# A change to a kernel

A Trainium2 kernel in raw Bass. Each change is traced through the code before it is run; then its result is given, and at the end why.

## The inputs

From the reference program:

~~~python
D_MODEL = 2048
BATCH = 1
SEQ = 256
DEPTH = 2
DEC_BATCH = 8
DEC_SEQ = 4
PAST_LEN = 1024
PAGE_SIZE = 128
D_A = D_MODEL // 2
A_GROUPS = 8
A_CHUNK = 128
B_HEADS = 8
B_HEAD_DIM = (D_MODEL // 2) // B_HEADS
D_B = B_HEADS * B_HEAD_DIM
MOBA_BLOCK = 256
MOBA_TOPK = 3
Q_BLOCK = 128
D_C = D_MODEL
CONV_W = 31
N_AB = (DEPTH + 1) // 2
N_CONV = DEPTH // 2
EPS = 1e-6
NEG = -1e30
kernel_name = 'hybrid_chunkmlp_moba_conformer_decode_step'
_drawn_inputs = setup_inputs
def setup_inputs(seed: int = 0) -> dict:
    key = jax.random.key(seed)
    ks = jax.random.split(key, 32)
    f = jnp.float32
    n_pages = PAST_LEN // PAGE_SIZE
    n_phys = (DEC_BATCH * n_pages * 5) // 4
    nrm = lambda k, s, sc: jax.random.normal(k, s, f) * sc
    d_ab_in = 3 * D_A + 4 * D_B
    perm = jax.random.permutation(ks[5], n_phys)[:DEC_BATCH * n_pages]
    return {
        'x_prompt': nrm(ks[0], (BATCH, SEQ, D_MODEL), 1.0),
        'x_sample': nrm(ks[1], (DEC_BATCH, DEC_SEQ, D_MODEL), 1.0),
        'cache_b_k': nrm(ks[2], (N_AB, n_phys, PAGE_SIZE, B_HEADS, B_HEAD_DIM), 1.0),
        'cache_b_v': nrm(ks[3], (N_AB, n_phys, PAGE_SIZE, B_HEADS, B_HEAD_DIM), 1.0),
        'state_c_conv': nrm(ks[4], (N_CONV, DEC_BATCH, CONV_W - 1, D_C), 0.5),
        'page_table': perm.reshape(DEC_BATCH, n_pages).astype(jnp.int32),
        'c_prompt': nrm(ks[6], (BATCH, D_MODEL), 1.0),
        'c_sample': nrm(ks[7], (DEC_BATCH, D_MODEL), 1.0),
        'ada_w': nrm(ks[8], (DEPTH, D_MODEL, 3 * D_MODEL), 0.5 * D_MODEL ** -0.5),
        'ada_b': nrm(ks[9], (DEPTH, 3 * D_MODEL), 0.01),
        'norm_g': 1.0 + nrm(ks[10], (DEPTH, D_MODEL), 0.05),
        'ab_w_in': nrm(ks[11], (N_AB, D_MODEL, d_ab_in), D_MODEL ** -0.5),
        'a_ln_g': 1.0 + nrm(ks[12], (N_AB, D_A), 0.05),
        'a_ln_b': nrm(ks[13], (N_AB, D_A), 0.05),
        'a_ws': nrm(ks[14], (N_AB, A_GROUPS, A_CHUNK, A_CHUNK), A_CHUNK ** -0.5),
        'a_bs': 1.0 + nrm(ks[15], (N_AB, A_GROUPS, A_CHUNK), 0.1),
        'ab_w_out': nrm(ks[16], (N_AB, D_A + D_B, D_MODEL), (D_A + D_B) ** -0.5),
        'c_w_in': nrm(ks[17], (N_CONV, D_MODEL, 3 * D_C), D_MODEL ** -0.5),
        'c_conv_w': nrm(ks[18], (N_CONV, CONV_W, D_C), CONV_W ** -0.5),
        'c_conv_b': nrm(ks[19], (N_CONV, D_C), 0.01),
        'c_ln_g': 1.0 + nrm(ks[20], (N_CONV, D_C), 0.05),
        'c_ln_b': nrm(ks[21], (N_CONV, D_C), 0.05),
        'c_w_out': nrm(ks[22], (N_CONV, D_C, D_MODEL), D_C ** -0.5),
        'final_norm_g': 1.0 + nrm(ks[23], (D_MODEL,), 0.05),
    }
def setup_inputs(seed=0):
    import zlib
    import numpy as np
    out = dict(_drawn_inputs(seed))
    spreads = {}
    factors = {'ada_b': 3.653, 'a_bs': 5.728, 'c_conv_b': 8.0, 'c_ln_g': 8.0, 'c_ln_b': 8.0}
    for name, (base, spread) in spreads.items():
        noise = np.random.default_rng([zlib.crc32(name.encode()), seed]).standard_normal(out[name].shape)
        drawn = base * np.exp(spread * noise) if base else spread * noise
        out[name] = __import__('jax').numpy.asarray(drawn.astype(out[name].dtype))
    for name, factor in factors.items():
        out[name] = (out[name] * factor).astype(out[name].dtype)
    return out
~~~

## The kernel

This version passes the check below. Parts that the changes do not touch are left out, as marked.

~~~python
from contextlib import ExitStack
import concourse.bass as bass
from concourse import mybir
F32 = mybir.dt.float32
F32R = mybir.dt.float32r
I32 = mybir.dt.int32
ACT = mybir.ActivationFunctionType
ALU = mybir.AluOpType
AX = mybir.AxisListType
P = 128
D = 2048
KC = D // P
SEQ = 256
NS, DS = 8, 4
SR0 = SEQ
R = SEQ + NS * DS
HEADS, HD = 8, 128
DA = 1024
GC = DA // P
# ... lines 20 to 24 left out
HALO = CW - 1
NC9 = 1 + NS
EPS = 1e-6
# ... lines 28 to 30 left out
PAIRS_QKV, PAIRS_REST, PAIRS_OUT, PAIRS_AB, PAIRS_Z = 12, 16, 8, 16, 8
P_QKV = 0
P_REST = P_QKV + PAIRS_QKV
P_OUT0 = P_REST + PAIRS_REST
P_AB = P_OUT0 + PAIRS_OUT
P_Z = P_AB + PAIRS_AB
P_OUT1 = P_Z + PAIRS_Z
X_QKV = 8
X_K = X_QKV + 6
X_REST = X_K + 8
X_OUT0 = X_REST + 12
X_AB = X_OUT0 + 2
A_QKV, A_REST, A_OUT0, A_AB = 8, 14, 18, 20
TAPROWS = 72
EXPOS = HALO + DS
def trunk(nc, x_prompt, x_sample, cache_k, cache_v, state_conv, page_table, c_prompt, c_sample, ada_w, ada_b,
# ... lines 47 to 65 left out
    with ExitStack() as ctx:
        def sb(name, shape, dt=F32):
            return ctx.enter_context(nc.sbuf_tensor(name, shape, dt))
        def sem(name):
            return ctx.enter_context(nc.semaphore(name))
        XT = sb("XT", [P, KC, R])
        HH = sb("HH", [P, KC, R], F32R)
        HL = sb("HL", [P, KC, R], F32R)
        NACT = 56 * R
        ACTS = sb("ACTS", [P, NACT])
        WRAW = sb("WRAW", [P, 4, 4, 256])
        WHI = sb("WHI", [P, 4, 4, 256], F32R)
        WLO = sb("WLO", [P, 4, 4, 256], F32R)
        XR = sb("XR", [P, 4, 2048])
        CT = sb("CT", [P, KC, 32])
        ADA = sb("ADA", [P, 48, NC9])
        VT = sb("VT", [P, 208])
        IDENT = sb("IDENT", [P, P])
# ... lines 84 to 89 stand in the diff
        RB = SCR[:, 0:R]
        SQ = [SCR[:, R:2 * R], SCR[:, 2 * R:3 * R]]
        ADAS = SCR[:, R:R + 512]
        PTAB = SCR[0:1, R + 512:R + 576].bitcast(I32)
        RZ = SCR[:, 0:2]
# ... lines 95 to 97 left out
        V_FIN = VT[:, 96:112]
        V_ADAB = VT[:, 112:208]
        def A(lo, n, parts=P):
            return ACTS[0:parts, lo:lo + n]
        def chunks(first, n):
            return A(first * R, n * R).rearrange("p (c r) -> p c r", r=R)
        Q, K, V = chunks(0, 8), chunks(8, 8), chunks(16, 8)
# ... lines 105 to 109 left out
        HOFF = KC * (SEQ + HALO + NS * EXPOS)
        HF = A(HOFF, KC * R).rearrange("p (c r) -> p c r", r=R)
        o = 24 * R
        KROW = [A(o, DA), A(o + 1024, DA), A(o + 2048, DA, 32)]
        VROW = [A(o + 3072, DA), A(o + 4096, DA)]
        PMASK = A(o + 5120, 384)
        PP = [A(o + 5504, 384), A(o + 5888, 384)]
        PPT = [A(o + 6272, 384), A(o + 6656, 384)]
# ... lines 118 to 145 left out
        GP = SEQ + HALO + NS * EXPOS
        GLU = A(0, KC * GP).rearrange("p (c n) -> p c n", n=GP)
        Y = HF
        STROW = [A(HOFF, D, 120), A(HOFF + D, D, 120)]
        EX = A(HOFF + KC * R, EXPOS * TAPROWS).rearrange("p (o l) -> p o l", l=TAPROWS)
        Z = XR[:].rearrange("p a n -> p (a n)")[:, 0:KC * R].rearrange("p (c r) -> p c r", r=R)
        YROW = [A(HOFF, D), A(HOFF + D, D), A(HOFF + 2 * D, D, 32)]
# ... lines 153 to 156 left out
        s_ident = sem("identity_built")
# ... lines 158 to 160 left out
        s_pmx, s_kv, s_res, s_res2, ada_part = (sem("pa_max"), sem("kv_stored"), sem("residual_added"),
# ... lines 162 to 165 left out
        cl_rdy, ln_mean, ln_y, ln_r, ln_s, ln_z, f_cpa, f_cpd, s_fin = (sem(n) for n in (
# ... lines 167 to 169 left out
        w_hi, w_lo, w_used = sem("w_hi"), sem("w_lo"), sem("w_used")
        acc_free = sem("acc_free")
        x_rdy = [sem(f"x_rdy{c}") for c in range(4)]
        x_used = sem("x_used")
        ada_cp, ada_tr, ada_done = sem("ada_copied"), sem("ada_turned"), sem("ada_done")
        s_sq, s_sqmm = sem("squares_ready"), sem("squares_summed")
        s_hf, s_hh, s_hl = sem("rows_normalised"), sem("input_hi"), sem("input_lo")
        s_act, s_dve, s_pool = sem("act_chain"), sem("dve_chain"), sem("pool_chain")
        s_stat, s_root = sem("statistic_ready"), sem("root_ready")
# ... lines 179 to 190 left out
        pts_rdy = sem("probs_staged")
        o_row, o_tr, o_cp = sem("o_row"), sem("o_turned"), sem("o_copied")
        g_ws, g_wst, g_wsc, g_act, g_vt, g_mix, g_bs = (sem("ws_masked"), sem("ws_turned"), sem("ws_copied"),
            sem("gate_acts"), sem("va_turned"), sem("mixed"), sem("bs_loaded"))
        st_ld, st_tr, st_cp = sem("state_loaded"), sem("state_turned"), sem("state_copied")
# ... lines 196 to 201 stand in the diff
        OUTS = [0]
        chain_n = {"act": 0, "dve": 0, "pool": 0}
        chain_sem = {"act": s_act, "dve": s_dve, "pool": s_pool}
        def link(eng, who, ins):
            chain_n[who] += 1
            ins.then_inc(chain_sem[who], 1)
            eng.wait_ge(chain_sem[who], chain_n[who])
        def bc(ap, shape):
            return ap.to_broadcast(shape)
        def part(ap):
            return ap.rearrange("p c (s i) -> p c s i", i=DS)
        def store(eng, dst, src):
            eng.dma_start(dst, src).then_inc(s_out, 16)
            OUTS[0] += 1
        def load_w(sp, p, c, w_v, col, first=False, turn=0):
# ... lines 217 to 220 left out
        def load_pair(sp, p, w_v, col, first=False, turn=0):
            for c in range(4):
                load_w(sp, p, c, w_v, col, first, turn)
        def split_hi(act, p, c, first=False):
            act.wait_ge(w_raw[c], 16 * p + 16)
            if not first:
                act.wait_ge(w_used, 4 * (p - 1) + c + 1)
            act.activation(WHI[:, c], WRAW[:, c], ACT.Copy).then_inc(w_hi, 1)
        def split_lo(eng, p, c):
            eng.wait_ge(w_hi, 4 * p + c + 1)
            eng.tensor_tensor(WLO[:, c], WRAW[:, c], WHI[:, c].bitcast(F32), ALU.subtract).then_inc(w_lo, 1)
        def split_hi4(act, p, first=False):
            for c in range(4):
                split_hi(act, p, c, first)
        def split_lo4(eng, p):
            for c in range(4):
                split_lo(eng, p, c)
        def products(pe, p, parity, inputs, first=False, turn=0):
            if not first:
                pe.wait_ge(acc_free, p - 1)
            for c in range(4):
                pe.wait_ge(w_lo, 4 * p + c + 1)
                pe.wait_ge(s_hl, inputs + 4 * c + 4)
                for kk in range(4):
                    k = 4 * ((c + turn) % 4) + kk
                    for n in range(2):
                        out = PS[:, ACC[2 * parity + n], 0:R]
                        whi, wlo = WHI[:, c, kk, n * P:(n + 1) * P], WLO[:, c, kk, n * P:(n + 1) * P]
                        s, e = c == 0 and kk == 0, c == 3 and kk == 3
                        pe.matmul(out, whi, HH[:, k, :], start=s, stop=False)
                        pe.matmul(out, whi, HL[:, k, :], start=False, stop=False)
                        last = pe.matmul(out, wlo, HH[:, k, :], start=False, stop=e)
                last.then_inc(w_used, 1)
        def copy_out(dve, p, parity, n):
            dve.wait_ge(w_used, 4 * p + 4)
            dst = A(n * R, 2 * R) if isinstance(n, int) else ACTS[:, bass.ds(n * R, 2 * R)]
            dve.tensor_copy(dst.rearrange("p (c r) -> p c r", r=R),
                            PS[:, 2 * parity:2 * parity + 2, 0:R]).then_inc(acc_free, 1)
        def add_gated(dve, p, parity, n, seq):
            dve.wait_ge(w_used, 4 * p + 4)
# ... lines 261 to 278 stand in the diff
                    sp.wait_ge(x_used, 4 * (quad - 1) + c + 1)
                for half in range(2):
                    k = 4 * c + 2 * half
                    sp.dma_start(XR[:, c, half * 1024:(half + 1) * 1024].rearrange("p (k n) -> p k n", k=2),
                                 ada_v[layer, :, k:k + 2, bass.ds(col, 512)]).then_inc(x_rdy[c], 16)
# ... lines 284 to 292 left out
        def ada_copy(act, quad, a, first=False):
            act.wait_ge(x_used, 4 * quad + 4)
            if not first:
                act.wait_ge(ada_tr, a)
            act.activation(ADAS, PS[:, M0, :], ACT.Copy).then_inc(ada_cp, 1)
        def ada_turn(pe, a, first=False):
# ... lines 299 to 303 left out
            last.then_inc(ada_tr, 1)
        def ada_reduce(dve, a, b, layer):
            dve.wait_ge(ada_tr, a + 1)
            dst = ADA[:, bass.ds(4 * b, 4), :]
            src = PS[:, M1, :].rearrange("p (m j r) -> p m r j", m=4, j=4)[:, :, 0:NC9, :]
            dve.tensor_reduce(dst, src, AX.X, ALU.add).then_inc(ada_part, 1)
            dve.wait_ge(ada_part, a + 1)
            bias = V_ADAB[:, bass.ds(48 * layer + 4 * b, 4)]
            dve.tensor_tensor(dst, dst, bc(bias.unsqueeze(2), [P, 4, NC9]), ALU.add).then_inc(ada_done, 1)
        def scale_times_gain(dve, layer):
            sc = ADA[:, 16:32, :]
            link(dve, "dve", dve.tensor_scalar(sc, sc, 1.0, None, ALU.add))
            link(dve, "dve", dve.tensor_tensor(sc, sc, bc(V_NORM[:, 16 * layer:16 * layer + 16].unsqueeze(2), [P, 16, NC9]), ALU.mult))
        def squares(act, src, n, base):
            for k in range(n):
                if base + k >= 2:
                    act.wait_ge(s_sqmm, base + k - 1)
                act.activation(SQ[k % 2], src[:, k, :], ACT.Square).then_inc(s_sq, 1)
        def sum_squares(pe, n, base, bank):
            for k in range(n):
                pe.wait_ge(s_sq, base + k + 1)
                pe.matmul(PS[:, bank, 0:R], ONES[:], SQ[k % 2], start=k == 0, stop=k == n - 1).then_inc(s_sqmm, 1)
        def variance_inverse(dve, base, bank, width, stat):
            dve.wait_ge(s_sqmm, base)
            link(dve, "dve", dve.tensor_scalar(RB, PS[:, bank, 0:R], 1.0 / width, EPS, ALU.mult, ALU.add))
            dve.reciprocal(RB, RB).then_inc(s_stat, 1)
        def root(act, n):
            act.wait_ge(s_stat, n)
            act.activation(RB, RB, ACT.Sqrt).then_inc(s_root, 1)
        def normalise(dve, n, base):
            dve.wait_ge(s_root, n)
            xs, hs = part(XT[:, :, SR0:R]), part(HF[:, :, SR0:R])
            link(dve, "dve", dve.tensor_tensor(HF[:, :, SR0:R], XT[:, :, SR0:R],
                                               bc(RB[:, SR0:R].unsqueeze(1), [P, KC, NS * DS]), ALU.mult))
            link(dve, "dve", dve.tensor_tensor(hs, hs, bc(ADA[:, 16:32, 1:NC9].unsqueeze(3), [P, KC, NS, DS]), ALU.mult))
            link(dve, "dve", dve.tensor_tensor(hs, hs, bc(ADA[:, 0:16, 1:NC9].unsqueeze(3), [P, KC, NS, DS]), ALU.add))
            for k in range(KC + 2):
                if k < KC:
                    dve.tensor_tensor(HF[:, k, 0:SEQ], XT[:, k, 0:SEQ], RB[:, 0:SEQ], ALU.mult).then_inc(s_hf, 1)
                if k >= 2:
                    lo_part(dve, HF, k - 2, k - 2, base + k - 2)
        def lo_part(dve, src, k, dst, count):
            dve.wait_ge(s_hh, count + 1)
            dve.tensor_tensor(HL[:, dst, :], src[:, k, :], HH[:, dst, :].bitcast(F32), ALU.subtract).then_inc(s_hl, 1)
        def modulate(act, hf_base, used):
            if used:
                act.wait_ge(w_used, used)
            for k in range(KC):
                act.wait_ge(s_hf, hf_base + k + 1)
                link(act, "act", act.activation(HF[:, k, 0:SEQ], HF[:, k, 0:SEQ], ACT.Identity,
                                                bias=ADA[:, k, 0:1], scale=ADA[:, 16 + k, 0:1]))
                act.activation(HH[:, k, :], HF[:, k, :], ACT.Copy).then_inc(s_hh, 1)
        def start_act(act):
            act.wait_ge(s_cz, 1)
            act.dma_start(CROW[0:1, :], c_prompt).then_inc(s_crow, 16)
            act.dma_start(CROW[1:NC9, :], c_sample).then_inc(s_crow, 16)
# ... lines 360 to 363 left out
            for t, rows in ((norm_g.rearrange("l (k p) -> (l k) p", p=P), 32),
# ... lines 365 to 370 left out
                act.dma_start(VROWS1[at:at + rows, :], t).then_inc(s_vec, 16)
# ... lines 372 to 379 left out
            with act.Fori(4, 6) as a:
                ada_copy(act, a, a)
            act.wait_ge(ada_tr, 6)
            act.wait_ge(s_setup_cp, 4 + KC)
            squares(act, XT, KC, 0)
            act.wait_ge(s_sqmm, KC)
            act.dma_start(PTAB, page_table.rearrange("(a s) t -> a (s t)", a=1)).then_inc(s_ptab, 16)
            with act.Fori(6, 8) as a:
                ada_copy(act, a, a)
            root(act, 1)
# ... lines 390 to 396 stand in the diff
            last.then_inc(s_setup_pe, 1)
            pe.wait_ge(s_vec, 9 * 16)
            pe.transpose(PS[:, M2, 0:112], VROWS1, IDENT[0:112, 0:112])
            pe.transpose(PS[:, M2, 112:208], VROWS2, IDENT[0:96, 0:96]).then_inc(s_setup_pe, 1)
            pe.wait_ge(s_setup_cp, 1)
            for k in range(KC):
                last = pe.transpose(PS[:, M3, k * CW:(k + 1) * CW], CWROW[:, k * P:(k + 1) * P], IDENT[0:CW, 0:CW])
            last.then_inc(s_setup_pe, 1)
            pe.wait_ge(s_consts, 1)
            pe.transpose(PS[:, ACC[3], 0:P], ROWSEED, IDENT[:]).then_inc(s_setup_pe, 1)
# ... lines 407 to 428 left out
        def start_dve(dve):
            dve.wait_ge(s_setup_pe, 1)
            dve.tensor_copy(CT[:], PS[:, M3, :].rearrange("p (k c) -> p k c", c=32)).then_inc(s_setup_cp, 1)
            dve.wait_ge(s_setup_pe, 2)
            dve.tensor_copy(VT[:], PS[:, M2, 0:208]).then_inc(s_setup_cp, 1)
            dve.wait_ge(s_setup_pe, 3)
            dve.tensor_copy(CWT[:], PS[:, M3, 0:KC * CW].rearrange("p (k c) -> p k c", c=CW)).then_inc(s_setup_cp, 1)
# ... lines 436 to 449 left out
            for k in range(KC):
                dve.wait_ge(s_setup_pe, 5 + k)
                dve.tensor_copy(XT[:, k, :], PS[:, ACC[k % 4], 0:R]).then_inc(s_setup_cp, 1)
            with dve.Fori(4, 6) as a:
                ada_reduce(dve, a, a, 0)
            variance_inverse(dve, KC, M3, D, 1)
            with dve.Fori(6, 8) as a:
                ada_reduce(dve, a, a, 0)
            dve.wait_ge(ada_done, 8)
            scale_times_gain(dve, 0)
            split_lo4(dve, 0)
            normalise(dve, 1, 0)
        def start_pool(pool):
            pool.memset(CROW, 0.0).then_inc(s_cz, 1)
            link(pool, "pool", pool.memset(IDENT[:], 0.0))
# ... lines 465 to 470 stand in the diff
                      allow_small_or_imprecise_dtypes=True)
            for h in range(HEADS):
                last = pool.memset(seed[32:33, :, h, :], SLOPES[h])
            link(pool, "pool", last)
            pool.sem_inc(s_consts, 1)
            pool.iota(BIAS, [[1, PAST]], base=-PAST, channel_multiplier=0, allow_small_or_imprecise_dtypes=True)
            pool.iota(IOTA4, [[0, NS], [1, DS]], base=0, channel_multiplier=0, allow_small_or_imprecise_dtypes=True)
            link(pool, "pool", pool.memset(OMASK, 0.0))
# ... lines 479 to 483 left out
            pool.sem_inc(s_consts, 1)
# ... lines 485 to 509 left out
        def qkv_dve(dve):
# ... lines 511 to 520 left out
            dve.wait_ge(acc_free, 12)
            dve.tensor_scalar(Q, Q, QSCALE, None, ALU.mult).then_inc(s_qs, 1)
        ROW_FILLS = ([(K, rt, half) for rt in range(3) for half in range(2)]
                     + [(V, rt, half) for rt in range(2) for half in range(2)])
        def rows_pe(pe):
            pe.wait_ge(acc_free, 12)
            for f, (t, rt, half) in enumerate(ROW_FILLS):
                if f >= 4:
                    pe.wait_ge((s_rowc, s_rowc2)[f % 2], (f - 4) // 2 + 1)
                rows = P if rt < 2 else NS * DS
# ... lines 531 to 538 left out
        def row_copy(eng, f):
            t, rt, half = ROW_FILLS[f]
            rows = P if rt < 2 else NS * DS
            dst = (KROW if f < 6 else VROW)[rt][:, half * 512:(half + 1) * 512]
# ... lines 543 to 563 left out
        def prompt_pe(pe):
# ... lines 565 to 568 left out
            for h in range(HEADS + 2):
                if h < HEADS:
                    if h >= 2:
                        pe.wait_ge(s_pb, h - 1)
                    bank = ACC[h % 2]
# ... lines 574 to 584 left out
                if 0 <= g < HEADS:
# ... lines 586 to 588 left out
                    bank, pt = (M2, M3)[g % 2], PPT[g % 2]
# ... lines 590 to 686 left out
        def kphase_act(act):
# ... lines 688 to 692 left out
            for b in range(2):
                with act.Fori(0, 4) as tp:
                    for j in range(4):
                        for hh in (0, 2):
                            dst = kt_wait(act, 4 * b + tp, j, hh)
# ... lines 698 to 705 left out
        def kphase_dve(dve):
# ... lines 707 to 722 left out
            for b in range(2):
                with dve.Fori(0, 4) as tp:
                    q = 4 * b + tp
                    for j in range(4):
                        for hh in (1, 3):
                            dst = kt_wait(dve, q, j, hh)
# ... lines 729 to 811 left out
        def o_place(dve, b):
            dve.wait_ge(o_tr, b + 1)
            for h in range(HEADS):
                src = PS[:, M2 + h // 4, (h % 4) * P:(h % 4 + 1) * P].rearrange("p (j g q) -> p j g q", j=4, g=HEADS)[:, :, h, :]
                dst = Q[:, h, SR0 + 16 * b:SR0 + 16 * b + 16].rearrange("p (j q) -> p j q", j=4)
# ... lines 817 to 847 left out
        MIXS = A(24 * R + 2048, 256).rearrange("p (g s t) -> p g s t", g=GC, s=NS)
        MIXT = A(16 * R + 2048, 256).rearrange("p (g s t) -> p g s t", g=GC, s=NS)
# ... lines 850 to 915 left out
        def gmlp_dve(dve):
            dve.wait_ge(g_mean, 1)
            link(dve, "dve", dve.tensor_scalar(RB, PS[:, M0, 0:R], 1.0 / DA, None, ALU.mult))
            dve.tensor_tensor(VA, VA, bc(RB.unsqueeze(1), [P, GC, R]), ALU.subtract).then_inc(g_ln, 1)
            dve.wait_ge(g_act, 3)
            dve.wait_ge(o_cp, 2)
            dve.tensor_tensor(Q, Q, ZB, ALU.mult).then_inc(g_yb, 1)
# ... lines 923 to 925 left out
            dve.wait_ge(s_root, 2)
            link(dve, "dve", dve.tensor_tensor(VA, VA, bc(RB.unsqueeze(1), [P, GC, R]), ALU.mult))
            for k in range(GC):
                dve.tensor_scalar(VA[:, k, :], VA[:, k, :], V_ALNG[:, k:k + 1], V_ALNB[:, k:k + 1], ALU.mult, ALU.add).then_inc(g_vn, 1)
            dve.wait_ge(g_wst, 1)
            dve.tensor_copy(WST, PS[:, M2:M3 + 1, :].rearrange("p a (g t) -> p (a g) t", t=P)).then_inc(g_wsc, 1)
            for x in range(2):
                dve.wait_ge(g_vt, 2 * x + 2)
                dve.tensor_copy(VAROW[:, x, 512:1024], PS[:, ACC[2 * x + 1], :]).then_inc(g_vcd, 1)
            dve.wait_ge(g_vt, 5)
            dve.tensor_copy(AVROW[:, 512:1024], PS[0:NS * DS, M3, :]).then_inc(g_av, 1)
# ... lines 937 to 940 left out
            for s in range(DS):
                n = DS - s
                w = W4.rearrange("p (g t s) -> p g t s", g=GC, t=DS)[:, :, s:, s].unsqueeze(2)
                dst = MIXS if s == 0 else MIXT
# ... lines 945 to 958 left out
            dve.tensor_tensor(VA, VA, ZA, ALU.mult).then_inc(g_ya, 1)
            for k in range(GC):
                lo_part(dve, VA, k, k, KC + GC + k)
        def out0_pe(pe):
            pe.wait_ge(g_mr, GC)
            with pe.Fori(0, 2) as i:
                p = P_OUT0 + 4 * i
                ada_sum_block(pe, X_OUT0 + i, A_OUT0 + i)
                products(pe, p, 0, KC, turn=2)
                products(pe, p + 1, 1, KC, turn=2)
# ... lines 969 to 995 stand in the diff
            pool.wait_ge(s_kv, 16 * 6)
            pool.memset(GLU[:, :, 0:HALO], 0.0).then_inc(s_zero, 1)
            for t in range(2):
                pool.dma_start(STROW[t], state_conv[0, 4 * t:4 * t + 4].rearrange("s w d -> (s w) d")).then_inc(st_ld, 16)
            store(pool, conv_sample[0, :, 0:HALO - DS, :], state_conv[0, :, DS:HALO, :])
        def state_pe(pe):
            pe.wait_ge(st_ld, 32)
            for f in range(8):
                t, g = f // 4, f % 4
                bank = (M2, M3)[f % 2]
                if f >= 2:
                    pe.wait_ge(st_cp, f - 1)
                for x in range(4):
                    last = pe.transpose(PS[:, bank, x * 120:(x + 1) * 120], STROW[t][:, (4 * g + x) * P:(4 * g + x + 1) * P],
                                        IDENT[0:120, 0:120])
                last.then_inc(st_tr, 1)
        def state_act(act):
            for f in range(8):
                t, g = f // 4, f % 4
                act.wait_ge(st_tr, f + 1)
                dst = GLU[:, 4 * g:4 * g + 4, SEQ + HALO:GP].rearrange("p c (s o) -> p c s o", o=EXPOS)
# ... lines 1017 to 1034 stand in the diff
            dve.tensor_copy(GLU[:, bass.ds(m, 2), HALO:HALO + SEQ], PS[:, 0:2, 0:SEQ])
            dst = GLU[:, bass.ds(m, 2), SEQ + HALO:GP].rearrange("p c (s o) -> p c s o", o=EXPOS)[:, :, :, HALO:EXPOS]
            dve.tensor_copy(dst, part(PS[:, 0:2, SR0:R])).then_inc(acc_free, 1)
        def glu_gate(dve, d):
            m = 2 * d
            dve.wait_ge(acc_free, P_AB + 2 * d + 2)
            sig = Y[:, bass.ds(m, 2), :]
            g = GLU[:, bass.ds(m, 2), HALO:HALO + SEQ]
            dve.tensor_tensor(g, g, sig[:, :, 0:SEQ], ALU.mult)
            g = GLU[:, bass.ds(m, 2), SEQ + HALO:GP].rearrange("p c (s o) -> p c s o", o=EXPOS)[:, :, :, HALO:EXPOS]
            dve.tensor_tensor(g, g, part(sig[:, :, SR0:R]), ALU.mult).then_inc(s_glu, 1)
        def sigmoid_b(act, d):
            act.wait_ge(w_used, 4 * (P_AB + 2 * d + 1) + 4)
            act.wait_ge(acc_free, P_AB + 2 * d + 1)
            act.activation(Y[:, bass.ds(2 * d, 2), :], PS[:, 2:4, 0:R], ACT.Sigmoid).then_inc(acc_free, 1)
        def spread(act, m, piece, first=False):
# ... lines 1051 to 1055 left out
            src = bass.AP(tensor=gp.tensor, offset=gp.offset, ap=[gp.ap[0], [1, hi - lo], [4, 64]])
            act.activation(EX[:, lo:hi, 0:64], src, ACT.Copy)
            srcs = g[:, SEQ + HALO:GP].rearrange("p (s o) -> p o s", o=EXPOS)[:, lo:hi, :]
            act.activation(EX[:, lo:hi, 64:TAPROWS], srcs, ACT.Copy).then_inc(s_ex, 1)
        TAPN = CW + 1
        def taps(dve, m, w0, w1):
            y = Y[:, bass.ds(m, 1), :].rearrange("p c r -> p (c r)")
            n0 = TAPN * m
            for w in range(w0, w1):
# ... lines 1065 to 1068 left out
                src = EX[:, w:w + DS, :].rearrange("p o l -> p (o l)")
                tap = CWT[:, bass.ds(m, 1), w:w + 1].rearrange("p a b -> p (a b)")
                dst = y if w % 2 == 0 else RB
# ... lines 1072 to 1077 left out
                else:
                    ins = dve.scalar_tensor_tensor(dst, src, tap, dst, ALU.mult, ALU.add)
                ins.then_inc(s_tap, 1)
            if w1 == CW:
                dve.wait_ge(s_tap, n0 + CW)
                dve.tensor_tensor(y, y, RB, ALU.add).then_inc(s_tap, 1)
# ... lines 1084 to 1095 left out
        def spread_part(act, m, p, s, last=False):
# ... lines 1097 to 1166 left out
        def z_act(act):
            for i in range(2):
                for s in range(4):
                    p = P_Z + 4 * i + s
                    act.wait_ge(w_used, 4 * p + 4)
                    n = 2 * (p - P_Z)
                    act.activation(Z[:, n:n + 2, :], PS[:, 2 * (s % 2):2 * (s % 2) + 2, 0:R], ACT.Silu).then_inc(acc_free, 1)
# ... lines 1174 to 1182 left out
        def cln_pool(pool):
            pool.wait_ge(s_tap, TAPN * KC)
            pool.tensor_copy(CL[:, :, 0:HALO], GLU[:, :, SEQ:SEQ + HALO])
            src = GLU[:, :, SEQ + HALO:GP].rearrange("p c (s o) -> p c s o", o=EXPOS)[:, :, :, HALO:EXPOS]
            pool.tensor_copy(CL[:, :, HALO:62].rearrange("p c (s i) -> p c s i", i=DS), src).then_inc(cl_rdy, 1)
        def cln_pe(pe):
            for k in range(KC):
                pe.wait_ge(s_tap, TAPN * (k + 1))
                last = pe.matmul(PS[:, M0, 0:R], ONES[:], Y[:, k, :], start=k == 0, stop=k == KC - 1)
            last.then_inc(ln_mean, 1)
            pe.wait_ge(cl_rdy, 1)
            pe.wait_ge(acc_free, P_OUT1)
# ... lines 1195 to 1208 stand in the diff
            for k in range(KC + 4):
                if k < KC:
                    dve.tensor_tensor(Y[:, k, :], Y[:, k, :], RB, ALU.mult).then_inc(ln_r, 1)
                if 2 <= k < KC + 2:
                    dve.wait_ge(ln_s, k - 1)
                    dve.tensor_tensor(YN[:, k - 2, :].rearrange("p (l i) -> p l i", i=DS),
                                      Y[:, k - 2, :].rearrange("p (i l) -> p l i", i=DS),
                                      Z[:, k - 2, :].rearrange("p (l i) -> p l i", i=DS), ALU.mult).then_inc(ln_z, 1)
# ... lines 1217 to 1223 stand in the diff
                    act.wait_ge(s_sqmm, base + k - 1)
                act.activation(SQ[k % 2], Y[:, k, :], ACT.Square).then_inc(s_sq, 1)
            root(act, 4)
            act.wait_ge(w_used, 4 * P_OUT1)
            for k in range(KC + 2):
                if k < KC:
                    act.wait_ge(ln_r, k + 1)
                    act.activation(Y[:, k, :], Y[:, k, :], ACT.Silu, bias=V_CLNB[:, k:k + 1], scale=V_CLNG[:, k:k + 1]).then_inc(ln_s, 1)
                if k >= 2:
                    act.wait_ge(ln_z, k - 1)
# ... lines 1234 to 1279 stand in the diff
            pool.wait_ge(cp_cp, 1)
            store(pool, conv_prompt[0, 0], CPROW[0:HALO])
            for s in range(NS):
                store(pool, conv_sample[0, s, HALO - DS:HALO, :], CPROW[HALO + DS * s:HALO + DS * s + DS])
        def rest_col(n):
            return 256 * (24 + n if n < 4 else n - 4)
        @block.sync
        def _(sp):
# ... lines 1288 to 1319 left out
            for i in range(8):
                load_pair(sp, P_OUT0 + i, wout_v, 256 * i, turn=2)
                if i in (1, 5):
                    load_ada(sp, X_OUT0 + 1 + i // 4, 1, 512 * (7 + i // 4))
            for i in range(4):
                for s in range(4):
                    d = 2 * i + s // 2
                    load_pair(sp, P_AB + 4 * i + s, cin_v, 256 * d + D * (s % 2))
                if i < 3:
                    load_ada(sp, X_AB + i + 1, 1, 512 * (9 + i))
            with sp.Fori(0, 8) as i:
# ... lines 1331 to 1344 stand in the diff
        def _(pe):
            start_pe(pe)
            qkv_pe(pe)
            rows_pe(pe)
            prompt_pe(pe)
            kphase_pe(pe)
            rest_pe(pe)
# ... lines 1352 to 1358 stand in the diff
            out1_pe(pe)
        @block.scalar
        def _(act):
            start_act(act)
# ... lines 1363 to 1424 left out
~~~

## The check

Each version is built for the chip and then run in the instruction-level simulator with its race detector on. The run must end, and the outputs must be finite and agree with the reference within bounds. A version can fail by a data race, a semaphore race, a deadlock, NaN or inf, wrong values, a read of memory that it has not written, or a refusal by the build. The simulator fills memory that was never written with NaN and refuses most reads of bytes that still belong to an earlier tile.

## Change 1, to the kernel above

~~~diff
--- before.py
+++ after.py
@@ -84,6 +84,7 @@
         ONES = sb("ONES", [P, P])
         SCR = sb("SCR", [P, 3 * R])
         CWT = sb("CWT", [P, KC, CW])
+        RT = sb("RT", [P, 4])
         PS = ctx.enter_context(nc.psum_tensor("PS", [P, 8, 512], F32))
         ACC = [0, 1, 2, 3]
         M0, M1, M2, M3 = 4, 5, 6, 7
@@ -196,6 +197,9 @@
         s_glu, s_ex, s_tap = sem("glu_ready"), sem("taps_spread"), sem("taps_done")
         cp_tr, cp_cp = sem("conv_rows_turned"), sem("conv_rows_copied")
         f_tr, f_row = sem("final_turned"), sem("final_scaled")
+        n1_sq, n1_add, n1_sum, n1_mod = sem("x1_squares"), sem("x1_squares_added"), sem("x1_squares_summed"), sem("x1_modulated")
+        n2_sq, n2_add, n2_sum = sem("x2_squares"), sem("x2_squares_added"), sem("x2_squares_summed")
+        f_end0, f_end1 = sem("y_by_dve"), sem("y_by_act")
         s_out = sem("outputs_stored")
         s_zero = sem("halo_zeroed")
         block = ctx.enter_context(nc.Block())
@@ -261,18 +265,18 @@
             if seq is not None:
                 dve.wait_ge(s_res, seq)
             gate = ADA[:, bass.ds(32 + n, 2), :]
-            tmp = RB[:, 0:64].rearrange("p (c s i) -> p c s i", c=2, i=DS)
             acc = PS[:, 2 * parity:2 * parity + 2, SR0:R]
-            dve.tensor_tensor(tmp, part(acc), bc(gate[:, :, 1:NC9].unsqueeze(3), [P, 2, NS, DS]),
+            dve.tensor_tensor(part(acc), part(acc), bc(gate[:, :, 1:NC9].unsqueeze(3), [P, 2, NS, DS]),
                               ALU.mult).then_inc(s_res2, 1)
             for x in range(2):
                 xt = XT[:, bass.ds(n + x, 1), 0:SEQ].rearrange("p c r -> p (c r)")
                 g0 = ADA[:, bass.ds(32 + n + x, 1), 0:1].rearrange("p a b -> p (a b)")
-                last = dve.scalar_tensor_tensor(xt, PS[:, 2 * parity + x, 0:SEQ], g0, xt, ALU.mult, ALU.add)
-            last.then_inc(acc_free, 1)
+                dve.scalar_tensor_tensor(xt, PS[:, 2 * parity + x, 0:SEQ], g0, xt, ALU.mult, ALU.add)
             dve.wait_ge(s_res2, (0 if seq is None else seq) + 1)
             xs = XT[:, bass.ds(n, 2), SR0:R]
-            dve.tensor_tensor(xs, xs, tmp.rearrange("p c s i -> p c (s i)"), ALU.add).then_inc(s_res, 1)
+            dve.tensor_tensor(xs, acc, xs, ALU.add).then_inc(s_res, 1)
+            dve.wait_ge(s_res, (0 if seq is None else seq) + 1)
+            dve.sem_inc(acc_free, 1)
         def load_ada(sp, quad, layer, col, first=False):
             for c in range(4):
                 if not first:
@@ -390,7 +394,7 @@
             split_hi4(act, 0, first=True)
             modulate(act, 0, 0)
         def start_pe(pe):
-            pe.wait_ge(s_ident, 2)
+            pe.wait_ge(s_ident, 3)
             pe.wait_ge(s_silu, 1)
             for k in range(KC):
                 last = pe.transpose(PS[:, M3, k * 32:(k + 1) * 32], CROW[:, k * P:(k + 1) * P], IDENT[0:32, 0:32])
@@ -465,6 +469,7 @@
             pool.affine_select(out=IDENT[:], in_=IDENT[:], compare_op=ALU.not_equal, fill=1.0, base=0,
                                pattern=[[-1, P]], channel_multiplier=1).then_inc(s_ident, 1)
             pool.memset(ONES[:], 1.0).then_inc(s_ident, 1)
+            pool.memset(RT[:], 1.0).then_inc(s_ident, 1)
             link(pool, "pool", pool.memset(ROWSEED, 0.0))
             seed = ROWSEED.rearrange("p (j h q) -> p j h q", j=4, h=HEADS)
             pool.iota(ROWSEED[0:1, :], [[0, 4], [0, HEADS], [1, DS]], base=0, channel_multiplier=0,
@@ -969,27 +974,41 @@
                 ada_turn(pe, A_OUT0 + i)
                 products(pe, p + 2, 0, KC, turn=2)
                 products(pe, p + 3, 1, KC, turn=2)
+        SQ2 = [A(13536 + 2 * R * x, 2 * R).rearrange("p (c r) -> p c r", r=R) for x in range(3)]
+        S2 = A(13536 + 6 * R, 2 * R).rearrange("p (c r) -> p c r", r=R)
+        def pair_square(act, x):
+            act.wait_ge(s_res, x + 1)
+            if x >= 3:
+                act.wait_ge(n1_add, x - 2)
+            act.activation(SQ2[x % 3], XT[:, 2 * x:2 * x + 2, :], ACT.Square).then_inc(n1_sq, 1)
+        def pair_add(dve, x):
+            dve.wait_ge(n1_sq, x + 1)
+            if x == 0:
+                dve.tensor_copy(S2, SQ2[0]).then_inc(n1_add, 1)
+            else:
+                dve.wait_ge(n1_add, x)
+                dve.tensor_tensor(S2, S2, SQ2[x % 3], ALU.add).then_inc(n1_add, 1)
         def out0_act(act):
-            for i in range(2):
-                p = P_OUT0 + 4 * i
-                if i:
-                    split_hi4(act, p)
-                ada_copy(act, X_OUT0 + i, A_OUT0 + i)
-                split_hi4(act, p + 1)
-                split_hi4(act, p + 2)
-                split_hi4(act, p + 3)
+            for x in range(8):
+                if x:
+                    split_hi4(act, P_OUT0 + x)
+                if x in (0, 4):
+                    ada_copy(act, X_OUT0 + x // 4, A_OUT0 + x // 4)
+                if x >= 2:
+                    pair_square(act, x - 2)
         def out0_dve(dve):
-            for i in range(4):
-                p = P_OUT0 + 2 * i
-                if i:
+            for x in range(8):
+                p = P_OUT0 + x
+                if x:
                     split_lo4(dve, p)
-                    add_gated(dve, p - 1, 1, 4 * i - 2, 2 * i - 1)
-                if i in (1, 3):
-                    ada_reduce(dve, A_OUT0 + i // 2, 6 + i // 2, 1)
-                split_lo4(dve, p + 1)
-                add_gated(dve, p, 0, 4 * i, 2 * i if i else None)
+                    add_gated(dve, p - 1, (x - 1) % 2, 2 * x - 2, x - 1 if x > 1 else None)
+                if x in (2, 6):
+                    ada_reduce(dve, A_OUT0 + x // 4, 6 + x // 4, 1)
+                if x >= 3:
+                    pair_add(dve, x - 3)
             add_gated(dve, P_AB - 1, 1, 14, 7)
-            scale_times_gain(dve, 1)
+            for x in range(5, 8):
+                pair_add(dve, x)
         def state_pool(pool):
             pool.wait_ge(s_hl, 2 * KC)
             pool.wait_ge(g_avst, 16)
@@ -1017,18 +1036,51 @@
                 act.activation(dst[:, :, 4 * t:4 * t + 4, 0:HALO],
                                PS[:, (M2, M3)[f % 2], 0:480].rearrange("p (c s w) -> p c s w", c=4, w=HALO),
                                ACT.Copy).then_inc(st_cp, 1)
+        def norm1_pe(pe):
+            pe.wait_ge(n1_add, 8)
+            pe.wait_ge(st_cp, 8)
+            for x in range(2):
+                last = pe.matmul(PS[:, M3, 0:R], ONES[:], S2[:, x, :], start=x == 0, stop=x == 1)
+            last.then_inc(n1_sum, 1)
         def norm1_act(act):
+            pair_square(act, 6)
+            pair_square(act, 7)
+            act.activation(RT[:, 3:4], RT[:, 3:4], ACT.Sqrt)
             split_hi4(act, P_AB)
-            act.wait_ge(s_res, 8)
-            act.wait_ge(ada_tr, A_AB)
-            squares(act, XT, KC, KC + GC)
-            act.wait_ge(s_sqmm, 2 * KC + GC)
             root(act, 3)
-            modulate(act, KC, 4 * P_AB)
+            act.wait_ge(w_used, 4 * P_AB)
+            for k in range(KC):
+                if k % 2 == 0:
+                    act.wait_ge(s_hf, KC + k // 4 + 1)
+                    link(act, "act", act.activation(HF[:, k, 0:SEQ], HF[:, k, 0:SEQ], ACT.Identity,
+                                                    bias=ADA[:, k, 0:1], scale=ADA[:, 16 + k, 0:1]))
+                else:
+                    act.wait_ge(n1_mod, k // 2 + 1)
+                act.activation(HH[:, k, :], HF[:, k, :], ACT.Copy).then_inc(s_hh, 1)
         def norm1_dve(dve):
-            variance_inverse(dve, 2 * KC + GC, M3, D, 3)
+            scale_times_gain(dve, 1)
+            dve.wait_ge(n1_sum, 1)
+            link(dve, "dve", dve.tensor_scalar(RB, PS[:, M3, 0:R], 1.0 / D, EPS, ALU.mult, ALU.add))
+            dve.reciprocal(RB, RB).then_inc(s_stat, 1)
             dve.wait_ge(st_tr, 8)
-            normalise(dve, 3, 2 * KC)
+            dve.wait_ge(s_root, 3)
+            for q in range(5):
+                if q < 4:
+                    ks = slice(4 * q, 4 * q + 4)
+                    hs = part(HF[:, ks, SR0:R])
+                    link(dve, "dve", dve.tensor_tensor(HF[:, ks, SR0:R], XT[:, ks, SR0:R],
+                                                       bc(RB[:, SR0:R].unsqueeze(1), [P, 4, NS * DS]), ALU.mult))
+                    link(dve, "dve", dve.tensor_tensor(hs, hs, bc(ADA[:, 16 + 4 * q:20 + 4 * q, 1:NC9].unsqueeze(3), [P, 4, NS, DS]), ALU.mult))
+                    link(dve, "dve", dve.tensor_tensor(hs, hs, bc(ADA[:, 4 * q:4 * q + 4, 1:NC9].unsqueeze(3), [P, 4, NS, DS]), ALU.add))
+                    dve.tensor_tensor(HF[:, ks, 0:SEQ], XT[:, ks, 0:SEQ], bc(RB[:, 0:SEQ].unsqueeze(1), [P, 4, SEQ]),
+                                      ALU.mult).then_inc(s_hf, 1)
+                    dve.wait_ge(s_hf, KC + q + 1)
+                    for k in (4 * q + 1, 4 * q + 3):
+                        dve.tensor_scalar(HF[:, k, 0:SEQ], HF[:, k, 0:SEQ], ADA[:, 16 + k, 0:1], ADA[:, k, 0:1],
+                                          ALU.mult, ALU.add).then_inc(n1_mod, 1)
+                if q:
+                    for k in range(4 * q - 4, 4 * q):
+                        lo_part(dve, HF, k, k, 2 * KC + k)
         def glu_in(dve, d):
             m = 2 * d
             dve.wait_ge(w_used, 4 * (P_AB + 2 * d) + 4)
@@ -1195,14 +1247,14 @@
             for k in range(KC):
                 last = pe.transpose(PS[0:62, ACC[k // 4], (k % 4) * P:(k % 4 + 1) * P], CL[:, k, :], IDENT[:])
             last.then_inc(cp_tr, 1)
-            sum_squares(pe, KC, 2 * KC + GC, M1)
+            sum_squares(pe, KC, KC + GC, M1)
             pe.wait_ge(cp_cp, 1)
         def cln_dve(dve):
             dve.wait_ge(ln_mean, 1)
             link(dve, "dve", dve.tensor_scalar(RB, PS[:, M0, 0:R], 1.0 / D, None, ALU.mult))
             for k in range(KC):
                 dve.tensor_tensor(Y[:, k, :], Y[:, k, :], RB, ALU.subtract).then_inc(ln_y, 1)
-            variance_inverse(dve, 3 * KC + GC, M1, D, 4)
+            variance_inverse(dve, 2 * KC + GC, M1, D, 4)
             dve.wait_ge(s_root, 4)
             dve.wait_ge(cl_rdy, 1)
             dve.wait_ge(cp_tr, 1)
@@ -1217,7 +1269,7 @@
                 if k >= 4:
                     lo_part(dve, YN, k - 4, k - 4, 3 * KC + k - 4)
         def cln_act(act):
-            base = 2 * KC + GC
+            base = KC + GC
             for k in range(KC):
                 act.wait_ge(ln_y, k + 1)
                 if k >= 2:
@@ -1234,46 +1286,106 @@
                     act.activation(HH[:, k - 2, :], YN[:, k - 2, :], ACT.Copy).then_inc(s_hh, 1)
             act.wait_ge(cp_tr, 1)
             act.activation(CPROW.rearrange("p (a n) -> p a n", a=4), PS[0:62, 0:4, :], ACT.Copy).then_inc(cp_cp, 1)
+        YF = chunks(0, KC)
+        SF = SCR[:, R:3 * R].rearrange("p (c r) -> p c r", r=R)
+        TURNS = [(), (), (), (0, 1), (2,), (3, 4), (5,), (6, 7)]
+        def final_turn(pe, f):
+            g, rt = f // 3, f % 3
+            rows = P if rt < 2 else NS * DS
+            pe.wait_ge(f_row, 4 * g + 4)
+            if 2 <= f < 9:
+                pe.wait_ge((f_cpa, f_cpd)[f % 2], f // 2)
+            for x in range(4):
+                last = pe.transpose(PS[0:rows, FB[f], x * P:(x + 1) * P], YF[:, 4 * g + x, rt * P:rt * P + rows], IDENT[:])
+            last.then_inc(f_tr, 1)
+        FB = [(M0, M1)[f % 2] for f in range(9)] + ACC[1:]
         def out1_pe(pe):
-            with pe.Fori(0, 4) as i:
-                products(pe, P_OUT1 + 2 * i, 0, 3 * KC)
-                products(pe, P_OUT1 + 2 * i + 1, 1, 3 * KC)
-            sum_squares(pe, KC, 3 * KC + GC, M0)
-            for f in range(12):
-                rt, g = f // 4, f % 4
+            for x in range(8):
+                products(pe, P_OUT1 + x, x % 2, 3 * KC)
+                for f in TURNS[x]:
+                    final_turn(pe, f)
+            final_turn(pe, 8)
+            pe.wait_ge(acc_free, P_OUT1 + 8)
+            for f in range(9, 12):
+                final_turn(pe, f)
+            pe.wait_ge(n2_add, 8)
+            for rt in range(3):
                 rows = P if rt < 2 else NS * DS
-                pe.wait_ge(f_row, 4 * g + 4)
-                if f >= 8:
-                    pe.wait_ge((f_cpa, f_cpd)[f % 2], (f - 8) // 2 + 1)
-                for x in range(4):
-                    bank = (ACC + [M1, M2, M3, M0])[f % 8]
-                    last = pe.transpose(PS[0:rows, bank, x * P:(x + 1) * P], YF[:, 4 * g + x, rt * P:rt * P + rows], IDENT[:])
-                last.then_inc(f_tr, 1)
-        YF = chunks(0, KC)
+                for x in range(2):
+                    last = pe.matmul(PS[0:rows, ACC[0], rt:rt + 1], SF[:, x, rt * P:rt * P + rows], ONES[:, 0:1],
+                                     start=x == 0, stop=x == 1)
+            last.then_inc(n2_sum, 1)
+        def last_square(act, x):
+            act.wait_ge(s_res, 8 + x + 1)
+            if x:
+                act.wait_ge(n2_add, x)
+            act.activation(PS[:, M2:M3 + 1, 0:R], XT[:, 2 * x:2 * x + 2, :], ACT.Square).then_inc(n2_sq, 1)
+            for k in (2 * x, 2 * x + 1):
+                act.activation(YF[:, k, :], XT[:, k, :], ACT.Identity, scale=V_FIN[:, k:k + 1]).then_inc(f_row, 1)
+        def last_add(dve, x):
+            dve.wait_ge(n2_sq, x + 1)
+            if x == 0:
+                dve.tensor_copy(SF, PS[:, M2:M3 + 1, 0:R]).then_inc(n2_add, 1)
+            else:
+                dve.wait_ge(n2_add, x)
+                dve.tensor_tensor(SF, PS[:, M2:M3 + 1, 0:R], SF, ALU.add).then_inc(n2_add, 1)
+        def row_view(f):
+            g, rt = f // 3, f % 3
+            rows = P if rt < 2 else NS * DS
+            return YROW[rt][:, 512 * g:512 * g + 512], PS[0:rows, FB[f], :], rows, rt
         def out1_act(act):
-            with act.Fori(1, 8) as i:
-                split_hi4(act, P_OUT1 + i)
-            act.wait_ge(s_res, 16)
-            squares(act, XT, KC, 3 * KC + GC)
-            root(act, 5)
-            for f in range(0, 12, 2):
-                final_copy(nc.scalar, act, f).then_inc(f_cpa, 1)
-        def final_copy(eng, q, f):
-            rt, g = f // 4, f % 4
-            rows = P if rt < 2 else NS * DS
-            q.wait_ge(f_tr, f + 1)
-            dst, src = YROW[rt][:, g * 512:(g + 1) * 512], PS[0:rows, (ACC + [M1, M2, M3, M0])[f % 8], :]
-            return eng.activation(dst, src, ACT.Copy) if eng is nc.scalar else eng.tensor_copy(dst, src)
+            for x in range(8):
+                for f in TURNS[x - 1] if x else ():
+                    if f % 2 == 0:
+                        row_copy_out(act, f)
+                if x < 7:
+                    split_hi4(act, P_OUT1 + x + 1)
+                if x:
+                    last_square(act, x - 1)
+            last_square(act, 7)
+            act.activation(RT[:, 3:4], RT[:, 3:4], ACT.Sqrt)
+            for f in (6, 8):
+                row_copy_out(act, f)
+            act.wait_ge(s_stat, 5)
+            act.activation(RT[:, 0:3], RT[:, 0:3], ACT.Sqrt).then_inc(s_root, 1)
+            act.wait_ge(s_root, 5)
+            act.wait_ge(f_cpd, 4)
+            act.activation(YROW[1][:, 0:1536], YROW[1][:, 0:1536], ACT.Identity, scale=RT[:, 1:2])
+            act.wait_ge(f_tr, 11)
+            dst, src, rows, rt = row_view(10)
+            act.activation(dst, src, ACT.Identity, scale=RT[0:rows, rt:rt + 1]).then_inc(f_end1, 1)
+        def row_copy_out(act, f):
+            act.wait_ge(f_tr, f + 1)
+            dst, src, rows, rt = row_view(f)
+            act.activation(dst, src, ACT.Copy).then_inc(f_cpa, 1)
+        def row_copy_dve(dve, f):
+            dve.wait_ge(f_tr, f + 1)
+            dst, src, rows, rt = row_view(f)
+            dve.tensor_copy(dst, src).then_inc(f_cpd, 1)
         def out1_dve(dve):
-            with dve.Fori(0, 4) as i:
-                add_gated(dve, P_OUT1 + 2 * i, 0, 4 * i, 8 + 2 * i)
-                add_gated(dve, P_OUT1 + 2 * i + 1, 1, 4 * i + 2, 9 + 2 * i)
-            variance_inverse(dve, 4 * KC + GC, M0, D, 5)
+            for x in range(8):
+                for f in TURNS[x - 1] if x else ():
+                    if f % 2:
+                        row_copy_dve(dve, f)
+                add_gated(dve, P_OUT1 + x, x % 2, 2 * x, 8 + x)
+                if x:
+                    last_add(dve, x - 1)
+            dve.memset(RT[:, 0:3], 1.0)
+            last_add(dve, 7)
+            row_copy_dve(dve, 7)
+            dve.wait_ge(n2_sum, 1)
+            dve.tensor_scalar(RT[:, 0:2], PS[:, ACC[0], 0:2], 1.0 / D, EPS, ALU.mult, ALU.add)
+            link(dve, "dve", dve.tensor_scalar(RT[0:NS * DS, 2:3], PS[0:NS * DS, ACC[0], 2:3], 1.0 / D, EPS, ALU.mult, ALU.add))
+            dve.reciprocal(RT[:, 0:3], RT[:, 0:3]).then_inc(s_stat, 1)
             dve.wait_ge(s_root, 5)
-            for k in range(KC):
-                dve.scalar_tensor_tensor(YF[:, k, :], XT[:, k, :], V_FIN[:, k:k + 1], RB, ALU.mult, ALU.mult).then_inc(f_row, 1)
-            for f in range(1, 12, 2):
-                final_copy(nc.vector, dve, f).then_inc(f_cpd, 1)
+            dve.wait_ge(f_cpa, 5)
+            dve.wait_ge(f_tr, 12)
+            dve.wait_ge(f_cpd, 4)
+            for rt in (0, 2):
+                rows = P if rt < 2 else NS * DS
+                dve.tensor_scalar(YROW[rt][:, 0:1536], YROW[rt][:, 0:1536], RT[0:rows, rt:rt + 1], None, ALU.mult)
+                dst, src, rows, rt = row_view(9 + rt)
+                dve.tensor_scalar(dst, src, RT[0:rows, rt:rt + 1], None, ALU.mult).then_inc(f_end0, 1)
         def out1_pool(pool):
             with pool.Fori(1, 8) as i:
                 split_lo4(pool, P_OUT1 + i)
@@ -1331,14 +1443,11 @@
                 load_pair(sp, P_Z + i, cin_v, 2 * D + 256 * i)
             with sp.Fori(0, 8) as i:
                 load_pair(sp, P_OUT1 + i, cout_v, 256 * i)
-            sp.wait_ge(f_cpa, 2)
-            sp.wait_ge(f_cpd, 2)
+            sp.wait_ge(f_end0, 1)
             sp.dma_start(yp_v[0:P], YROW[0]).then_inc(s_fin, 16)
-            sp.wait_ge(f_cpa, 4)
-            sp.wait_ge(f_cpd, 4)
+            sp.wait_ge(f_end1, 1)
             sp.dma_start(yp_v[P:2 * P], YROW[1]).then_inc(s_fin, 16)
-            sp.wait_ge(f_cpa, 6)
-            sp.wait_ge(f_cpd, 6)
+            sp.wait_ge(f_end0, 2)
             sp.dma_start(ys_v, YROW[2]).then_inc(s_fin, 16)
             sp.wait_ge(s_fin, 48)
         @block.tensor
@@ -1352,7 +1461,7 @@
             gmlp_pe(pe)
             out0_pe(pe)
             state_pe(pe)
-            sum_squares(pe, KC, KC + GC, M3)
+            norm1_pe(pe)
             ab_pe(pe)
             z_pe(pe)
             cln_pe(pe)
~~~

### Trace

1. The diff, in order.
 - New SBUF `RT` [P,4].
 - Ten semaphores (n1_*, n2_*, f_end*).
 - `add_gated`: the sample product stays in PSUM instead of RB, and acc_free is raised by `sem_inc`.
 - `start_pe` waits `s_ident` 3; the pool memsets RT.
 - out0: SQ2 and S2 in ACTS at 13536, per-pair squares and adds, static loops.
 - norm1: two matmuls into M3, quad-wise normalise, odd chunks modulated on VectorE.
 - cln: the s_sqmm base drops by KC.
 - out1: squares in M2/M3, SF in SCR, turns interleaved in M0/M1 and ACC[1:], per-row scale from RT.
 - sync waits f_end0 and f_end1.

2. Does RT still fit? In bytes per partition: XT, HH, HL 3×18432 = 55296; ACTS 64512, giving 119808; WRAW, WHI, WLO 49152, giving 168960; XR 32768, giving 201728; CT 2048, ADA 1728, VT 832, IDENT and ONES 1024, SCR 3456, CWT 1984, giving 212800. RT adds 16, so 212816. The Trainium skill's SBUF page leaves about 208 KiB, which is 212992. It fits, with a thin margin.

3. `add_gated`. VectorE writes `part(acc)` as fp32 in columns 256..287 with one PSUM input, which the PSUM page permits. The XT update reads columns 0..255, disjoint. `wait_ge(s_res2, seq+1)` precedes `tensor_tensor(xs, acc, xs)`, again one PSUM input. Could `sem_inc(acc_free)` fire early, being a sequencer operation? `dve.wait_ge(s_res, seq+1)` sits before it, and that count comes from the last reader's completion on a FIFO engine. The bank is free when the count rises.

4. s_res counts in out0: x=1 has seq None, giving 1; x=2 has seq 1; x=7 has seq 6, n=12; the tail has seq 7, n=14, giving 8. Parity (x-1)%2 matches the PE's 0,1,0,1. In out1, seq 8+x runs 8..15, ending at 16.

5. Can out0 deadlock? ACT x=2 splits P_OUT0+2, then `pair_square(0)` waits s_res 1, made by VectorE at x=1 after lo of P_OUT0+1, whose hi is already issued. VectorE x=3 `pair_add(0)` waits n1_sq 1, already issued. ACT x=5 `pair_square(3)` waits n1_add 1, from VectorE x=3. ACT x=7 `pair_square(5)` waits n1_add 3, from VectorE x=5. In the tail, pair_add 5 has its square; squares 6 and 7 wait n1_add 4 and 5, which precede. The ada copies stay at x=0 and 4, and the reductions at x=2 and 6 follow the turns after products 1 and 5. No cycle.

6. Placement of SQ2 and S2. HF is 8928..13535, so SQ2 takes 13536..15263 and S2 15264..15839, inside 16128. STROW ends at 13024 and GLU at 8928, so state loading is disjoint. EX overlaps, but ACT writes EX only after `root(act, 3)`, whose s_stat follows n1_sum. Earlier users of these words in the gate phase are partly left out; the first square follows s_res 1, issued after VectorE finished its gate work. AVROW's address is unseen and is not judged.

7. The removed `wait_ge(ada_tr, A_AB)` kept ADAS from being overwritten by SQ in SCR. Do the new squares still hit ADAS? They go to ACTS, so that use is gone. scale_times_gain reads ADA 16..31 after the block-7 reduction; later s_res2 and s_res waits on the same engine cover its completion.

8. norm1. PE waits n1_add 8 and st_cp 8 before M3. For q=0, VectorE raises s_hf to 17, then waits 17, then makes n1_mod 1 and 2 for k=1 and 3. ACT k=1 waits 1, k=3 waits 2, k=5 waits 3, k=15 waits 8; even k waits KC+k//4+1. `lo_part` for q-1 waits s_hh 2*KC+k+1, matching the old base. ACT's HH overwrite waits w_used 4*P_AB, and HF over STROW waits st_tr 8.

9. s_sqmm: start 16, gate 8, cln now 24..40. The three cln sites use KC+GC as base and 2*KC+GC as target, which agree. s_stat and s_root reach 3 in norm1, 4 in cln and 5 at the end.

10. out1 progress. Turn 0 needs f_row 4, from last_square(1) at ACT x=2, needing s_res 10 from VectorE x=1. ACT x=4 copies f=0; turn 2 waits f_cpa 1. At x=5, turn 3 waits f_cpd 1 (VectorE x=4) and turn 4 waits f_cpa 2 (ACT x=5). Turn 5 waits f_cpd 2 (VectorE x=6). Turn 7 waits f_cpd 3 (VectorE x=7). Turn 8 waits f_cpa 4, copy 6 after last_square(7), which needs s_res 16 and n2_add 7, both reachable. Turns 9 to 11 follow acc_free P_OUT1+8 and use banks 1, 2, 3; the sums use bank 0.

11. Banks. M0 is read by ACT and M1 by VectorE, each reused only after its copy count. M2/M3 are squared by ACT only after n2_add x. Is SF clear of old readers? SQ's PE reads ended before VectorE passed s_sqmm in cln. The YF and YROW ranges are the old ones, and s_res 9 puts them after the Y and YN readers.

12. RT. The pool writes it before s_ident 3, which PE's first work requires, so the ACT table warm-up on column 3 reads 1.0. Is VectorE's memset of columns 0..2 complete before the overwrite? n2_sum follows n2_add 8, issued after the memset. Column 2 keeps 1.0 above row 32. `link` guards the reciprocal, and s_stat 5 guards ACT.

13. Final rows. YROW[0] holds f=0,3,6 and YROW[2] holds f=2,5,8, covered by f_cpa 5 and f_cpd 4. YROW[1] holds 1,4,7: f_cpd 4 for 1 and 7, and s_root 5 covers ACT's own copy 4. row_view(9), (10), (11) give g=3 and rt 0, 1, 2. Squares contracted with ones give a sum per token as a row scalar. V_FIN is applied per channel before the turn, so the algebra equals the old product. `start` for later columns clears bits, not data, per the PSUM page. The stores wait on the second, later write of each row set.

14. Weighing: no fault follows from the printed lines. The riskiest new access is the in-place PSUM product, closed by `dve.wait_ge(s_res, ...)` ahead of `sem_inc(acc_free, 1)`. What remains open is the hidden gate-phase layout under SQ2 and the thin SBUF margin. The forecast is that the version passes.

Verdict before the run: it passes the check (chance of passing: 82 in 100).

### Result

The version passed the check. It also gave the right result on a Trainium2 chip.

## Why change 1 passed

A near version failed with a data race:

~~~text
PsumBankConflict: PSUM bank conflict (core 0): Activation READ(PS) and the earlier PE WRITE(PS) both use PSUM bank 4, partitions 0-31, and nothing orders them: the earlier instruction is PE instruction #8415 and engine Activation is only synchronized with PE instructions through #8411.
Prior Instruction I-7518 :  PE Matmult out=[dt.float32@PS_set+2432:[[4096, 128], [1, 128]]] in=[dt.float32@IDENT_set:[[128, 128], [1, 128]], dt.float32@ACTS_set+4320:[[16128, 128], [1, 128]]] start_tensor_calc=True stop_tensor_calc=True is_transpose=True tile_size=(128, 128) tile_position=(0, 0)  update:S[final_turned]++1
[cut]
~~~

From that version to this one:

~~~diff
--- before.py
+++ after.py
@@ -1294,10 +1294,10 @@
             rows = P if rt < 2 else NS * DS
             pe.wait_ge(f_row, 4 * g + 4)
-            if f >= 2:
+            if 2 <= f < 9:
                 pe.wait_ge((f_cpa, f_cpd)[f % 2], f // 2)
             for x in range(4):
                 last = pe.transpose(PS[0:rows, FB[f], x * P:(x + 1) * P], YF[:, 4 * g + x, rt * P:rt * P + rows], IDENT[:])
             last.then_inc(f_tr, 1)
-        FB = [(M0, M1)[f % 2] for f in range(9)] + [M0, M1, ACC[1]]
+        FB = [(M0, M1)[f % 2] for f in range(9)] + ACC[1:]
         def out1_pe(pe):
             for x in range(8):
@@ -1305,6 +1305,7 @@
                 for f in TURNS[x]:
                     final_turn(pe, f)
-            pe.wait_ge(acc_free, P_OUT1 + 7)
-            for f in range(8, 12):
+            final_turn(pe, 8)
+            pe.wait_ge(acc_free, P_OUT1 + 8)
+            for f in range(9, 12):
                 final_turn(pe, f)
             pe.wait_ge(n2_add, 8)
~~~

The weak place is the last four turns. `final_turn` waits by the parity of `f`, on `f_cpa` or `f_cpd`, which protects a bank only while `FB` alternates M0 and M1. In the near version `FB[9]` was M0, yet turn 9 waited `f_cpd` 4, VectorE's copies of M1. M0's last reader is ACT's copy of f=8, which raises `f_cpa` to 5, and nothing held turn 9 behind it.

The message fits exactly. `PS_set+2432` is 4·512 + 384, so bank 4, x=3. `ACTS_set+4320` is 15·288, chunk 15 with rt 0, so g=3 and f=9. The Activation read is likely the f=8 copy, whose wait `f_tr` 9 reaches PE only through #8411, four instructions before #8415.

Now `FB` ends in `ACC[1:]`. Turns 9 to 11 write banks 1, 2 and 3, and `pe.wait_ge(acc_free, P_OUT1 + 8)` puts them behind every `add_gated` reader, pair 7 in banks 2 and 3 included. With that, `2 <= f < 9` drops a parity wait that no longer names the bank's reader. The rule comes from the message and the PSUM page: two engines on one bank and quadrant need an order.

The trace in hindsight. The forecast was right. Steps 10 and 11 decided it: turns 9 to 11 after `acc_free` P_OUT1+8 in banks 1, 2, 3, sums in bank 0, M0 and M1 reused after their own copy counts. Recounted, the 212816 bytes, the `s_sqmm` range 24..40, the `s_res` counts and the `f_cpa`/`f_cpd` chain all hold. One step is false, in a count that decides nothing: step 1 gives ten new semaphores, and the diff adds nine, four `n1_*`, three `n2_*` and two `f_end*`. Step 14 names the in-place PSUM product as riskiest, while the near run failed at turn 9 in M0, which the trace never singled out. Steps 6 and 14 left the gate-phase layout under SQ2 open, and step 6's order for EX rests partly on left-out lines. The pass settles that layout and the thin SBUF margin for this build.

To carry over. When PSUM turns are spread over rotating banks with waits chosen by index parity, list for each turn the bank's last reader and check that the wait counts that reader, above all where the bank list stops alternating.
